# A change to a kernel

A Trainium2 kernel in raw Bass. Each change is traced through the code before it is run; then its result is given, and at the end why.

## The inputs

From the reference program:

~~~python
D_MODEL = 2048
BATCH = 1
SEQ = 256
DEPTH = 1
MEM_LEN = 256
MIX_W = D_MODEL
LRU_W = MIX_W // 4
LRU_BLOCKS = 4
LRU_CONV = 4
LRU_C = 8.0
ML_W = 3 * MIX_W // 8
ML_HEADS = 4
ML_DH = ML_W // ML_HEADS
ML_QKV_BLOCK = 4
ML_CONV = 4
ML_CHUNK = 128
MO_W = MIX_W - LRU_W - ML_W
MO_HEADS = 6
MO_DH = MO_W // MO_HEADS
MOBA_BLOCK = 256
MOBA_TOPK = 3
MOBA_Q_CHUNK = 16
XA_HEADS = 4
XA_DH = 128
XA_W = XA_HEADS * XA_DH
RMS_EPS = 1e-6
LN_EPS = 1e-5
NEG_INF = -1e30
SPLIT_SIZES = (LRU_W, LRU_W, ML_W, ML_W, ML_W, ML_HEADS, ML_HEADS, MO_W, MO_W, MO_W, MO_W)
IN_COLS = sum(SPLIT_SIZES)
SPLIT_POINTS = tuple(int(v) for v in np.cumsum(SPLIT_SIZES)[:-1])
DEPTH_2 = 2
GRID_W = 64
CTX_LEN = 256
N_MIXERS = 2
N_POOL_LAYERS = (DEPTH_2 + N_MIXERS - 1) // N_MIXERS
N_MLA_LAYERS = DEPTH_2 // N_MIXERS
POOL_WIDTH = D_MODEL
POOL_GROUPS = 4
POOL_GROUP_DIM = POOL_WIDTH // POOL_GROUPS
POOL_WINDOWS = (2, 4, 8, 16)
MLA_HEADS = 16
Q_LORA_RANK = 512
KV_LORA_RANK = 512
Q_BLOCK = 128
def setup_inputs(seed=0):
    out = dict(first_inputs(seed))
    for name, value in second_inputs(seed + 1).items():
        if name != "x":
            out[name + "_2"] = value
    return out
def setup_inputs(seed=0):
    import zlib
    import numpy as np
    out = dict(_drawn_inputs(seed))
    spreads = {}
    factors = {'mix_norm_g': 2.87,
     'lru_ba': 8.0,
     'lru_bx': 8.0,
     'ml_conv_b': 5.031,
     'ml_bi': 64.0,
     'ml_norm_g': 7.864,
     'xa_norm_g': 8.0,
     'mem_norm_g': 8.0,
     'ada_b_2': 3.274,
     'pool_b_grp_2': 8.0,
     'mla_q_norm_2': 3.429}
    for name, (base, spread) in spreads.items():
        noise = np.random.default_rng([zlib.crc32(name.encode()), seed]).standard_normal(out[name].shape)
        drawn = base * np.exp(spread * noise) if base else spread * noise
        out[name] = jnp.asarray(drawn.astype(out[name].dtype))
    for name, factor in factors.items():
        out[name] = (out[name] * factor).astype(out[name].dtype)
    return out
~~~

## The kernel

This version passes the check below. Parts that the changes do not touch are left out, as marked.

~~~python
from contextlib import ExitStack
import numpy as np
import concourse.bass as bass
from concourse import mybir
F32 = mybir.dt.float32
F32R = mybir.dt.float32r
ACT = mybir.ActivationFunctionType
ALU = mybir.AluOpType
AX = mybir.AxisListType
P = 128
T = 256
D = 2048
KD = D // P
GW = 512
KC = 4
# ... lines 16 to 18 left out
class Product:
    def __init__(self, name, w, chunks, groups, tiles, seqs, kind, k_groups=1, stride=GW, width=None, pack=None,
                 half=0, src="xs", dest=None, col0=0, korder=None, banks=8):
        self.name, self.w = name, w
        self.chunks = chunks
        self.groups = groups
        self.tiles = tiles
        self.seqs = seqs
        self.kind = kind
        self.stride = stride
        self.width = width or tiles * P
        self.pack = pack
        self.half = half
        self.src = src
        self.dest = dest
        self.col0 = col0
        self.korder = korder or list(range(chunks))
        self.banks = banks
        self.primed = 0
RINGS = {8: [0, 1, 2, 3, 5, 6, 7], 5: [0, 1, 2, 3, 7], 6: [0, 1, 2, 3, 6, 7], 4: [0, 1, 2, 3]}
def plan(steps):
    chunk = tile = turn = 0
    banks = 8
    count = {"dve": 0, "act": 0}
    last = {}
    for p in steps:
# ... lines 45 to 49 left out
        p.bank, p.bank_wait = {}, {}
        if p.banks != banks:
            turn, banks = 0, p.banks
        for i in range(p.groups):
            for n in range(p.tiles):
                if p.banks == 2:
                    bank = 2 * (i % 2) + n // 2
                    count[p.freed] += 1
                    p.bank[i, n], p.bank_wait[i, n] = bank, None if n % 2 else last.get(bank)
# ... lines 59 to 64 left out
                p.bank[i, n], p.bank_wait[i, n] = bank, last.get(bank)
# ... lines 66 to 86 left out
XAK, XAV = 32, 36
CT0 = 16
# ... lines 89 to 94 left out
class Steps:
    def __init__(self, sem, order):
        self.sem, self.order, self.done = sem, {key: n + 1 for n, key in enumerate(order)}, 0
        self.chain = None
    def inc(self, ins, *key):
        self.done += 1
        assert self.order[key] == self.done, (key, self.order[key], self.done)
        ins.then_inc(self.sem, 1)
        if self.chain:
            self.chain.wait_ge(self.sem, self.done)
    def wait(self, eng, *key):
        eng.wait_ge(self.sem, self.order[key])
def build(nc, a, out):
    w_in, w_out = a["w_in"][0], a["w_out"][0]
# ... lines 109 to 115 stand in the diff
    mixa = Product("mixa", w_out, 2, 4, 4, 1, "add1", half=1, dest=0, korder=[0, 1], banks=2)
    mixo = Product("mixo", w_out, 2, 4, 4, 1, "add1", half=1, dest=0, korder=[2, 3], banks=2)
    xq = Product("xq", wq, 4, 1, 4, 1, "root1", dest=40, banks=5)
    xo = Product("xo", wo, 1, 4, 4, 1, "add1", src="ps", dest=0, banks=6)
    pu = [Product(f"pu{g}", pw_in, 4, 1, 4, 2, "copy2", dest=("pool_u", g), col0=g * GW, banks=6) for g in range(4)]
    pg = [Product(f"pg{g}", a["pool_w_grp_2"][0][g], 1, 1, 4, 2, "grp", src="ps", dest=("y", 4 * g), banks=6) for g in range(4)]
    pgate = [Product(f"pgate{g}", pw_in, 4, 1, 4, 2, "gate2", dest=("y", 4 * g), col0=D + g * GW, banks=6) for g in range(4)]
    po = Product("po", pw_out, 4, 4, 4, 2, "gain2", src="mixed", dest=("y", 0), korder=[3, 2, 1, 0], banks=6)
    ckv = Product("ckv", mw_in, 4, 1, 4, 2, "copy2", dest=("y", 4), col0=GW, banks=6)
    kr = Product("kr", mw_in, 4, 1, 1, 2, "copy2", dest=("kr", 0), col0=2 * GW, width=64, pack="twice", banks=6)
    cq = Product("cq", mw_in, 4, 1, 4, 1, "copy1", dest=[32, 34, 36, 38], banks=6)
    GATES = [48 + 2 * k for k in range(8)] + [49 + 2 * k for k in range(8)]
    mg01 = Product("mg01", mw_in, 4, 2, 4, 1, "gate1", dest=GATES[0:8], col0=1088, banks=6)
    mg23 = Product("mg23", mw_in, 4, 2, 4, 1, "gate1", dest=GATES[8:16], col0=1088 + 2 * GW, banks=6)
    Q_SETS = [[44, 45, 46], [71, 72, 73]]
    KV_SETS = [[32, 34, 36, 38], [40, 67, 42, 69]]
    uq = [Product(f"uq{j}", mw_uq, 1, 1, 3, 1, "copy1", half=1, width=384, pack="heads", col0=384 * j, dest=Q_SETS[j % 2], banks=4)
          for j in range(8)]
    ukv = [Product(f"ukv{j}", mw_ukv, 1, 1, 4, 2, "copy2", src="ps", col0=GW * j, dest=KV_SETS[j % 2], banks=4) for j in range(8)]
    mo = Product("mo", mw_out, 4, 4, 2, 1, "token", width=GW, banks=4)
    pool_chain = [pu[3], pu[2], pg[3], pu[1], pg[2], pu[0], pg[1], pgate[3], pg[0], pgate[2], pgate[1], pgate[0], po]
    products = [kv, win_a, win_b, win_c, mixa, mixo, xq, xo] + pool_chain + [cq, mg01, ckv, kr, mg23]
    for j in range(8):
# ... lines 139 to 152 stand in the diff
            n = SPARSE[p].get(key[1:], 0) if p in SPARSE else ada.get(p, 0)
            UNITS[key] = list(range(unit, unit + n))
            unit += n
        if p is cq:
            assert unit == 160
    assert unit == 4 * 48
    ctx = ExitStack()
    with ctx:
# ... lines 161 to 165 left out
        def steps(name, order):
            st = Steps(sem(name), order)
            all_steps.append((name, st))
            return st
        BIG = sb("big", [P, NB, T])
        XS_AT = nc.sbuf_base
        XS = sb("operand", [P, KD, 2, 2 * T], F32R)
# ... lines 173 to 184 left out
        V, place, at = {}, {}, 0
# ... lines 186 to 192 left out
        MODS = sb("modulations", [P, 6, KD])
        SC = sb("silu_c", [P, 2, KD])
        ident = sb("ident", [P, P])
        ones = sb("ones", [P, P])
        RST = sb("rstd", [P, T])
        small = sb("small", [P, 64])
        EPS = small[:, 60:61]
        EPSLN = small[:, 61:62]
        EPSSQ = small[:, 62:63]
        PB = [ctx.enter_context(nc.psum_tensor(f"bank{i}", [P, 512], F32)) for i in range(8)]
        raw_ready = [[sem(f"raw_ready{n}{h}") for h in range(2)] for n in range(2)]
        hi_ready, lo_ready, chunk_done, tile_done = sem("hi_ready"), sem("lo_ready"), sem("chunk_done"), sem("tile_done")
        dve_freed, act_freed = sem("bank_freed_dve"), sem("bank_freed_act")
# ... lines 206 to 213 left out
        tr_done, tr_free = sem("transposed"), sem("transpose_moved")
        hf_ready, xh_ready, xs_ready = sem("normed"), sem("operand_high"), sem("operand_ready")
# ... lines 216 to 222 left out
        def sp_chunk(sp, p, i, j):
            c = p.chunk0 + p.chunks * i + j
            slot = c % 2
            cols = slice(p.col0 + p.stride * i, p.col0 + p.stride * i + p.width)
            for h in range(2):
                if c >= 2:
                    sp.wait_ge(lo_ready, 2 * (c - 2) + h + 1)
                row = (p.korder[j] * KC + 2 * h) * P
                src = p.w[row:row + 2 * P, cols].rearrange("(k p) n -> p k n", p=P)
                sp.dma_start(RAW[:, slot, 2 * h:2 * h + 2, 0:p.width], src).then_inc(raw_ready[slot][h], 16)
# ... lines 233 to 255 left out
        def act_high(act, p, i, j):
            c = p.chunk0 + p.chunks * i + j
            slot = c % 2
            for h in range(2):
                act.wait_ge(raw_ready[slot][h], 16 * (c // 2 + 1))
                if c >= 2:
                    act.wait_ge(chunk_done, 2 * (c - 2) + h + 1)
                ks = slice(2 * h, 2 * h + 2)
                for view in packed(p):
                    ins = nc.scalar.activation(view(HI[:, slot, ks, :], False), view(RAW[:, slot, ks, :], True), ACT.Copy)
                ins.then_inc(hi_ready, 1)
        def dve_low(dve, p, i, j):
            c = p.chunk0 + p.chunks * i + j
            slot = c % 2
            for h in range(2):
                dve.wait_ge(hi_ready, 2 * c + h + 1)
                ks = slice(2 * h, 2 * h + 2)
                for view in packed(p):
                    ins = nc.vector.tensor_sub(view(LO[:, slot, ks, :], False), view(RAW[:, slot, ks, :], True),
                                               view(HI[:, slot, ks, :], False).bitcast(F32))
                ins.then_inc(lo_ready, 1)
# ... lines 277 to 281 left out
        def dest_ap(p, i, n):
# ... lines 283 to 286 left out
            if isinstance(p.dest, tuple):
                where, t0 = p.dest
# ... lines 289 to 301 left out
        def act_evac(act, p, i, only=None):
            for n in range(p.tiles) if only is None else [only]:
                if p.kind == "copy1":
                    wait_tile(act, p, i, n)
                    nc.scalar.activation(dest_ap(p, i, n), PB[p.bank[i, n]][:, 0:T], ACT.Copy).then_inc(act_freed, 1)
                elif p.kind == "copy2":
# ... lines 308 to 310 left out
                    if p.dest[0] == "pool_u":
                        if p.dest[1] < 3:
                            act.wait_ge(split_lo, splits[f"pp{p.dest[1] + 1}"] + n + 1)
                        src = src.rearrange("p (s t) -> p s t", s=2)
                        d = d[:, :, 8:8 + T]
                    nc.scalar.activation(d, src, ACT.Copy).then_inc(act_freed, 1)
                elif p.kind == "grp":
# ... lines 318 to 321 left out
                    nc.scalar.activation(dest_ap(p, i, n), PB[p.bank[i, n]][:, :], ACT.Identity,
                                         bias=PBS[:, k:k + 1], scale=V["pool_s"][:, k:k + 1]).then_inc(act_freed, 1)
                elif p.kind == "gain2":
# ... lines 325 to 328 left out
                    for q in range(2):
                        nc.scalar.activation(d[:, q * T:(q + 1) * T], bank[:, q * T:(q + 1) * T], ACT.Copy,
                                             scale=MODS[:, 4 + q, k:k + 1])
                    if k >= 3:
                        po_dve.wait(act, "s", k - 2)
                    nc.scalar.activation(ACC2 if k == 0 else SQ2[k % 2], bank[:, :], ACT.Square).then_inc(act_freed, 1)
                elif p.kind == "gate1":
                    wait_tile(act, p, i, n)
                    nc.scalar.activation(dest_ap(p, i, n), PB[p.bank[i, n]][:, 0:T], ACT.Sigmoid).then_inc(gate_ready, 1)
                elif p.kind == "gate2":
# ... lines 339 to 343 left out
                    nc.scalar.activation(GT(p, n), PB[p.bank[i, n]][:, :], ACT.Sigmoid).then_inc(gate_ready, 1)
        def dve_evac(dve, p, i, only=None):
            for n in range(p.tiles) if only is None else [only]:
                d = dest_ap(p, i, n)
                if p.kind == "gate1":
                    dve.wait_ge(gate_ready, p.gate0 + p.tiles * i + n + 1)
                    nc.vector.tensor_tensor(d, d, PB[p.bank[i, n]][:, 0:T], ALU.mult).then_inc(dve_freed, 1)
                elif p.kind == "add1":
                    wait_tile(dve, p, i, n | 1 if p.banks == 2 else n)
# ... lines 353 to 359 stand in the diff
                    dve.wait_ge(dve_freed, p.free0 + n + 1)
                    nc.vector.tensor_tensor(d, GT(p, n), d, ALU.mult).then_inc(resid, 1)
        def dve_unit(dve, u):
            part, us = u % 8, u % 2
            dve.wait_ge(ada_loaded[us], 16 * (u // 2 + 1))
            if part == 0 and u >= 8:
                dve.wait_ge(ada_summed, u // 8)
            sides = 2 if u < 160 else 1
            for k in range(2):
                for v in range(sides):
                    if part == 0 and k == 0:
                        ins = nc.vector.tensor_scalar(ACC[:, v], ARAW[:, us, k], SC[:, v, 0:1], None, ALU.mult)
                    else:
                        dve.wait_ge(ada_link, links(u) + sides * k + v + 1 - sides)
                        ins = nc.vector.scalar_tensor_tensor(ACC[:, v], ARAW[:, us, k],
                                                             SC[:, v, 2 * part + k:2 * part + k + 1], ACC[:, v],
                                                             ALU.mult, ALU.add)
                    ins.then_inc(ada_link, 1)
        def dve_ada(dve, p, i, j):
            for u in UNITS[p.name, i, j]:
                dve_unit(dve, u)
# ... lines 381 to 397 left out
        def act_rows(act, turn, slabs):
            act.wait_ge(ada_summed, slabs)
            nc.scalar.activation(ROWS[turn], PB[4][0:48, :], ACT.Copy).then_inc(rows_moved, 1)
# ... lines 401 to 405 left out
        def pool_gate_rows(pool):
            pool.wait_ge(chunk_done, 2 * (mg23.chunk0 + mg23.chunks * mg23.groups))
            for q in range(4):
                bias = a["ada_b_2"][1:2, 2 * D + GW * q:2 * D + GW * (q + 1)]
                gain = a["post_norm_2"][1:2, GW * q:GW * (q + 1)]
                pool.dma_start(GATE_BIAS[q], halves(bias).to_broadcast([P, 2, T])).then_inc(gate_rows_in, 16)
# ... lines 412 to 426 left out
        def pe_block(pe, p, i, j, n, k):
            slot = (p.chunk0 + p.chunks * i + j) % 2
            bank = PB[p.bank[i, n]]
            kk = p.korder[j] * KC + k
            hi, lo = HI[:, slot, k, n * P:(n + 1) * P], LO[:, slot, k, n * P:(n + 1) * P]
            first, last = j == 0 and k == 0, j == p.chunks - 1 and k == KC - 1
# ... lines 433 to 445 left out
        def pe_chunk(pe, p, i, j, slab=None):
            c = p.chunk0 + p.chunks * i + j
            for h in range(2):
                pe.wait_ge(lo_ready, 2 * c + h + 1)
                for n in range(p.tiles):
                    if j == 0 and h == 0:
                        pe_bank(pe, p, i, n)
                    for k in (2 * h, 2 * h + 1):
                        ins = pe_block(pe, p, i, j, n, k)
                    if n == p.tiles - 1:
                        ins.then_inc(chunk_done, 1)
                    elif h == 1 and j == p.chunks - 1:
                        ins.then_inc(tile_done, 1)
            if slab is not None:
                pe_ada(pe, slab)
        def pe_half(pe, p, j, seq, tiles, last):
            c = p.chunk0 + j
            for h in range(2):
                pe.wait_ge(lo_ready, 2 * c + h + 1)
                for n in tiles:
                    if seq and h == 0:
                        pe_bank(pe, p, 0, n)
                    for k in (2 * h, 2 * h + 1):
                        slot, kk = c % 2, p.korder[j] * KC + k
# ... lines 470 to 497 left out
        def slab_after(p, i, j):
            done = [u // 8 for u in UNITS[p.name, i, j] if u % 8 == 7]
            return done[0] if done else None
        def sp_product(sp, p):
            for i in range(p.groups):
                for j in range(p.chunks):
                    sp_chunk(sp, p, i, j)
                    for u in UNITS[p.name, i, j]:
                        sp_unit(sp, u)
        PRIMED = {"front": [win_c], "cross": [xo]}
# ... lines 508 to 515 left out
        def act_product(act, p, former=None, last=True):
            for i in range(p.groups):
                for j in range(p.chunks):
                    if unprimed(p, i, j):
                        act_high(act, p, i, j)
                    if j == 0 and i:
                        act_evac(act, p, i - 1)
                    elif j == 0 and former:
# ... lines 524 to 534 stand in the diff
                for j in range(p.chunks):
                    if i == 0 and ready:
                        ready(pe, j)
                    pe_chunk(pe, p, i, j, slab_after(p, i, j))
        TOKT = {0: 32, 1: 48, 2: 48}
        XDEST = {0: CT0, 1: 0, 2: CT0}
        TURNED_BANK = {0: [5, 6], 1: [5, 6], 2: [6]}
# ... lines 542 to 546 left out
                sp.dma_start(tok(q)[:, :, cols], src[:, cols].rearrange("(a p) f -> p a f", p=P)).then_inc(tok_in[q][part], 16)
        def pe_turn(pe, q, kk):
            n, banks = 8 * q + kk, TURNED_BANK[q]
            pe.wait_ge(tok_in[q][kk // 2], 16)
            if n >= len(banks):
                pe.wait_ge(tr_free, n - len(banks) + 1)
            for s in range(4):
# ... lines 554 to 559 stand in the diff
            d = BIG[:, XDEST[q] + 2 * kk:XDEST[q] + 2 * kk + 2, :].rearrange("p k t -> p (k t)")
            nc.scalar.activation(d, PB[banks[kk % len(banks)]][:, :], ACT.Copy).then_inc(tr_free, 1)
        def src_tiles(n, k, count=1):
            t0, st = n["src"]
            if count == 1:
                return BIG[:, t0 + st * k, :]
            return BIG[:, t0 + st * k:t0 + st * (k + count - 1) + 1:st, :]
        def hf_tile(n, k):
            return BIG[:, n.get("work", HF0) + k % 4, :]
        def act_norm_high(act, n, first=0, last=None):
            for k in range(first, n["nk"] if last is None else last):
                act.wait_ge(hf_ready, n["hf0"] + k + 1)
                if n["shift"] is None:
                    nc.scalar.activation(n["dst"](k, 0), hf_tile(n, k), ACT.Copy).then_inc(xh_ready, 1)
                else:
                    nc.scalar.activation(n["dst"](k, 0), hf_tile(n, k), ACT.Identity, bias=n["shift"](k)).then_inc(xh_ready, 1)
        def dve_operand(dve, n, first, last):
            def low(k):
                dve.wait_ge(xh_ready, n["xh0"] + k + 1)
                hf, hi, lo = hf_tile(n, k), n["dst"](k, 0).bitcast(F32), n["dst"](k, 1)
                if n["shift"] is None:
                    nc.vector.tensor_sub(lo, hf, hi).then_inc(xs_ready, 1)
                else:
                    nc.vector.scalar_tensor_tensor(lo, hf, n["shift"](k), hi, ALU.add, ALU.subtract).then_inc(xs_ready, 1)
# ... lines 584 to 611 left out
        for name, n in norms.items():
            n["rst"] = own.get(name, RST[:, :])
        setup = steps("setup_dve", [("rows",), ("ones",), ("eps",), ("epsln",), ("epssq",), ("pick0",), ("pick1",), ("silu",)])
        sc_act, vec_turned = sem("silu_c_sigmoid"), sem("vectors_turned")
# ... lines 616 to 620 left out
        def dve_setup(dve):
            setup.inc(nc.vector.memset(VROW, 0.0), "rows")
            setup.inc(nc.vector.memset(ones[:, :], 1.0), "ones")
            setup.inc(nc.vector.memset(EPS, RMS_EPS), "eps")
            setup.inc(nc.vector.memset(EPSLN, LN_EPS), "epsln")
            setup.inc(nc.vector.memset(EPSSQ, RMS_EPS * RMS_EPS), "epssq")
# ... lines 627 to 641 stand in the diff
        def pe_front(pe):
            pe.wait_ge(ident_in, 16)
            for kk in range(8):
                pe_turn(pe, 0, kk)
            pe.wait_ge(vec_in[0], 16 * 12)
            pe.wait_ge(vec_in[1], 16 * 12)
# ... lines 648 to 675 stand in the diff
            s = nc.scalar.activation
            act.dma_start(ident[:, :], a["ident"]).then_inc(ident_in, 16)
# ... lines 678 to 712 stand in the diff
                    ins = s(HFX[q % 2][:, k, :], tile(4 * q + k), ACT.Copy, scale=V["mix_g"][:, 4 * q + k:4 * q + k + 1])
                front_act.inc(ins, "gx", q)
# ... lines 715 to 727 stand in the diff
            gained(2)
# ... lines 729 to 737 stand in the diff
                act.dma_start(spare(16 + n)[0:4, :], a["sel"][:, n * T:(n + 1) * T]).then_inc(sel_in, 16)
            act.dma_start(blockmask, a["blockmask"]).then_inc(blocks_in, 16)
            act.dma_start(mlmask, a["mlmask"]).then_inc(mask_in, 16)
            for n, w in enumerate(("ml_wq", "ml_wk", "ml_wv")):
                act.dma_start(MW[:, n], a[w][0].rearrange("(t g) i o -> (g i) t o", g=32)).then_inc(mw_in, 16)
            act_product(act, win_b, former=win_a)
            act_high(act, win_c, 0, 0)
        def dve_front(dve):
# ... lines 746 to 815 stand in the diff
        stages = {"pe": 0, "act": 0, "dve": 0}
        def stage_end(eng, me):
            stages[me] += 1
            eng.drain().then_inc(ends[me], 1)
            for other in ends:
                if other != me:
# ... lines 822 to 824 left out
        def dve_log1p(dve, st, y, t, z, z2, out_):
# ... lines 826 to 828 left out
            st.inc(v.reciprocal(t, t), "rec")
# ... lines 830 to 835 left out
            last = "h17"
            for c in (15, 13, 11, 9, 7, 5, 3):
                st.wait(dve, last)
                last = f"h{c}"
                st.inc(v.scalar_tensor_tensor(t, t, 1.0 / c, z2, ALU.add, ALU.mult), last)
            st.wait(dve, last)
# ... lines 842 to 861 left out
        def dve_conv(dve, st, first, src, dst, w, key):
            first.wait(dve, "c3", key)
            for j in (2, 1, 0):
                s = 3 - j
                if j < 2:
                    st.wait(dve, f"c{j + 1}", key)
# ... lines 868 to 871 left out
        def act_lru_tap(act, b):
            lru_tap.inc(nc.scalar.activation(xc(b), tile(LX + b), ACT.Identity, bias=V["lru_conv_b"][:, b:b + 1],
                                             scale=V["lru_conv_w"][:, 12 + b:13 + b]), "c3", b)
# ... lines 875 to 880 left out
            lru_dve.inc(v.scalar_tensor_tensor(sp4, spz, 2.0, spt, ALU.mult, ALU.add), "sp")
# ... lines 882 to 935 left out
        def act_split(act, name, k, src, dst):
            nc.scalar.activation(dst, src, ACT.Copy).then_inc(split_hi, 1)
# ... lines 938 to 957 left out
        def act_rates(act):
            s = nc.scalar.activation
            mg_dve.wait(act, "bm")
            mg_act.inc(s(rows(25).rearrange("p (c l) -> p c l", c=2), rB.rearrange("p (c l) -> p c l", c=2), ACT.Exp,
                         scale=-1.0), "em")
# ... lines 963 to 1051 left out
        def act_ml_tap(act, i):
            ml_tap.inc(nc.scalar.activation(UCT(i), tile(U + i), ACT.Identity, bias=V["ml_conv_b"][:, i:i + 1],
                                            scale=V["ml_conv_w"][:, 18 + i:19 + i]), "c3", i)
# ... lines 1055 to 1494 left out
        def act_attn(act, A):
# ... lines 1496 to 1502 left out
            for h in range(A.heads):
# ... lines 1504 to 1506 left out
                A.dve.wait(act, "nm", h)
# ... lines 1508 to 1539 left out
                st.inc(v.tensor_scalar(m[:, 0:2], m[:, 0:2], -scale_o, None, ALU.mult), "nm", h)
# ... lines 1541 to 1574 left out
        def pe_moba(pe, c):
# ... lines 1576 to 1610 left out
            if c == 0:
                pe.wait_ge(act_freed, win_c.free0 + 24)
# ... lines 1613 to 1629 left out
        def act_moba(act, c):
# ... lines 1631 to 1635 left out
            def exponentials(h):
                mb_dve.wait(act, "nm", h)
# ... lines 1638 to 1679 left out
                st.inc(v.tensor_scalar(mb_stat(h)[:, 0:2], mb_stat(h)[:, 0:2], -scale_o, None, ALU.mult), "nm", h)
# ... lines 1681 to 1712 left out
        def dve_mods(dve, l, turn):
# ... lines 1714 to 1716 left out
            for w in range(2):
                v.tensor_tensor(four_cols(MODS[:, 2 + w, :]), turned(turn)[:, w, 0:4, :], four_cols(V[f"ada_b{l}"][:, 0:16]), ALU.add).then_inc(md, 1)
                v.tensor_tensor(four_cols(MODS[:, w, :]), turned(turn)[:, w, 4:8, :], four_cols(V[f"ada_b{l}"][:, 16:32]), ALU.add).then_inc(md, 1)
                mdc[0] += 2
                dve.wait_ge(md, mdc[0])
                v.scalar_tensor_tensor(MODS[:, w, :], MODS[:, w, :], 1.0, V[f"pre{l}"], ALU.add, ALU.mult).then_inc(md, 1)
                mdc[0] += 1
        GFS = MODS[:, 4, :]
        def dve_final_gains(dve):
            v = nc.vector
            dve.wait_ge(md, mdc[0])
            v.tensor_tensor(MODS[:, 0, :], MODS[:, 0, :], V["final_g"], ALU.mult).then_inc(md, 1)
            v.tensor_tensor(GFS, V["final_g"], V["final_g"], ALU.mult).then_inc(md, 1)
            mdc[0] += 2
        def dve_gates(dve, l, turn):
# ... lines 1732 to 1734 left out
            for w in range(2):
                v.tensor_tensor(four_cols(MODS[:, 4 + w, :]), turned(turn)[:, w, 8:12, :], four_cols(V[f"ada_b{l}"][:, 32:48]), ALU.add).then_inc(md, 1)
                mdc[0] += 1
                dve.wait_ge(md, mdc[0])
                v.tensor_tensor(MODS[:, 4 + w, :], MODS[:, 4 + w, :], V[f"post{l}"], ALU.mult).then_inc(md, 1)
# ... lines 1740 to 1749 left out
        def pe_mixo(pe):
            def sums(i):
                for n in range(4):
                    mix_act.wait(pe, "s", 4 * i + n)
                    ins = pe.matmul(PB[5][:, 0:T], ones[:, :], SQM[n], start=i == 0 and n == 0, stop=i == 3 and n == 3)
                mix_pe.inc(ins, "s", i)
# ... lines 1756 to 1774 left out
            for j in range(4):
                mix_dve.wait(pe, "l", 4 * j + 3)
                pe_chunk(pe, xq, 0, j)
# ... lines 1778 to 1780 left out
                if j == 2:
                    sums(3)
        def act_mixo(act):
            s = nc.scalar.activation
            def operand(i):
                for n in range(4):
                    k = 4 * i + n
                    act.wait_ge(dve_freed, mixo.free0 + k + 1)
                    mix_act.inc(s(XS[:, k, 0, 0:T], tile(k), ACT.Copy, scale=V["xa_g"][:, k:k + 1]), "h", k)
                    if n == 0 and i:
                        mix_pe.wait(act, "s", i - 1)
                    mix_act.inc(s(SQM[n], tile(k), ACT.Square), "s", k)
            act.wait_ge(split_lo, splits["mo"] + 6)
            sp_turn(act, 2, a["ctx_2"][0])
            for c in range(8):
# ... lines 1796 to 1803 stand in the diff
                if c >= 6:
                    act.wait_ge(tr_free, 24)
                    for q in (2 * c - 12, 2 * c - 11):
                        ctx_act.inc(s(SQK[q], quarter(CT0, q), ACT.Square), "s", q)
                if i and j == 1:
                    operand(i - 1)
# ... lines 1810 to 1815 stand in the diff
                    ctx_act.inc(s(RXC, PB[6][:, 0:T], ACT.Sqrt, bias=EPS, scale=1.0 / D), "r")
                if j == 2:
                    act.wait_ge(chunk_done, 2 * (mixo.chunk0 + 8))
                    act_norm_high(act, norms["pre0c"], 0, 4)
                if j == 3:
                    act_norm_high(act, norms["pre0c"], 4, 8)
                    act.wait_ge(md, MODS0)
                    ctx_act.inc(s(GFS, GFS, ACT.Sqrt, bias=EPS), "gf")
                    mix_pe.wait(act, "s", 3)
                    root_act.inc(s(RST[:, :], PB[5][:, 0:T], ACT.Sqrt, bias=EPS, scale=1.0 / D), "r")
        def dve_mixo(dve):
            v = nc.vector
            def operand(i):
                for n in range(4):
                    k = 4 * i + n
                    mix_act.wait(dve, "h", k)
                    mix_dve.inc(v.scalar_tensor_tensor(XS[:, k, 1, 0:T], tile(k), V["xa_g"][:, k:k + 1],
                                                       XS[:, k, 0, 0:T].bitcast(F32), ALU.mult, ALU.subtract), "l", k)
# ... lines 1834 to 1858 left out
            ctx_dve.wait(dve, "rx")
# ... lines 1860 to 1863 left out
        def pe_xo(pe):
            def sums(i):
                for n in range(4):
                    xo_act.wait(pe, "s", 4 * i + n)
                    ins = pe.matmul(PB[5][:, 0:T], ones[:, :], SQM[n], start=i == 0 and n == 0, stop=i == 3 and n == 3)
                xo_pe.inc(ins, "s", i)
# ... lines 1870 to 1880 left out
        def act_xo(act):
            def squares(i):
                for n in range(4):
                    k = 4 * i + n
                    act.wait_ge(dve_freed, xo.free0 + k + 1)
                    if n == 0 and i:
                        xo_pe.wait(act, "s", i - 1)
                    xo_act.inc(nc.scalar.activation(SQM[n], tile(k), ACT.Square, scale=GFS[:, k:k + 1]), "s", k)
            nc.scalar.activation(small[:, 63:64], EPS, ACT.Sqrt).then_inc(root_table, 1)
# ... lines 1890 to 1921 left out
        PBS = small[:, 0:16]
        edges_in = sem("edge_factors_in")
        def GT(p, n):
            t0 = 32 if p is pgate[3] else 64
# ... lines 1926 to 1934 left out
        def dve_pool(dve, g, n):
# ... lines 1936 to 1953 left out
            last = "el"
            if g:
# ... lines 1956 to 1958 left out
                last = "er"
            st.wait(dve, last, g, n)
# ... lines 1961 to 1975 left out
        def act_gated(act, q):
            last = pg[0] if q == 3 else pgate[0]
            act.wait_ge(chunk_done, 2 * (last.chunk0 + last.chunks))
# ... lines 1979 to 1984 left out
        def act_pools(act):
            former = None
            for p in pool_chain[:-1]:
# ... lines 1988 to 2013 left out
                former = p
# ... lines 2015 to 2026 left out
            nc.scalar.activation(small[:, 63:64], EPS, ACT.Sqrt).then_inc(root_table, 1)
            act_high(act, cq, 0, 0)
            act_evac(act, po, po.groups - 1)
        def dve_pools(dve):
            former = None
            for p in pool_chain[:-1]:
# ... lines 2033 to 2078 left out
                former = p
# ... lines 2080 to 2102 left out
        def pe_pools(pe):
            for p in pool_chain:
# ... lines 2105 to 2107 left out
                if p is po:
                    ready = lambda e, j: e.wait_ge(split_lo, splits[f"py{po.korder[j]}"] + 4)
# ... lines 2110 to 2127 left out
        def dve_po_sum(dve, k):
            if k == 0:
                return
            dve.wait_ge(act_freed, po.free0 + k + 1)
            po_dve.inc(nc.vector.tensor_tensor(ACC2, ACC2, SQ2[k % 2], ALU.add), "s", k)
        yq = lambda s, q: BIG[:, YT0 + 8 * q + s:YT0 + 8 * q + s + 7:2, :]
        four = lambda r: r.unsqueeze(1).to_broadcast([P, 4, T])
# ... lines 2135 to 2142 left out
        def act_latents(act):
# ... lines 2144 to 2189 left out
            for i in range(2):
                for j in range(4):
# ... lines 2192 to 2198 left out
                    if i == 1 and j == 0:
                        act_evac(act, mg23, 0)
                        post_pe.wait(act, "kv")
# ... lines 2202 to 2208 left out
        def dve_latents(dve):
# ... lines 2210 to 2220 left out
            post_act.wait(dve, "rx")
# ... lines 2222 to 2266 left out
        def pe_latents(pe):
            xs = lambda n, k: pe.wait_ge(xs_ready, norms[n]["xs0"] + k)
            def sums(bank, src, c0=0):
                for k in range(4):
                    ins = pe.matmul(PB[bank][:, c0:c0 + T], ones[:, :], BIG[:, src + k, :], start=k == 0, stop=k == 3,
                                    skip_group_check=True)
                return ins
# ... lines 2274 to 2336 left out
        def dve_rope(dve, x, names, key):
# ... lines 2338 to 2340 left out
            st.wait(dve, names[1], *key)
# ... lines 2342 to 2346 left out
        before = lambda j, u, n: divmod(4 * j + u - n, 4)
# ... lines 2348 to 2432 left out
        def act_pairs(act):
            s = nc.scalar.activation
            def exponentials(a, u):
                m = AST[:, 2 * (u % 2):2 * (u % 2) + 2]
                la_dve.wait(act, "nm", a, u)
# ... lines 2438 to 2503 left out
                st.inc(v.tensor_scalar(m[:, 0:1], m[:, 0:1], -mla_scale, None, ALU.mult), "nm", a, u)
# ... lines 2505 to 2656 left out
        def dve_by_gates(dve, i, h):
            end_act.wait(dve, "q", i, h)
            cols = slice(GW * i, GW * (i + 1))
            nc.vector.tensor_tensor(halves(YT[:, h, cols]), halves(PB[mo.bank[i, h]][:, :]), GATE[i], ALU.mult).then_inc(dve_freed, 1)
        def dve_mo(dve):
# ... lines 2662 to 2669 left out
            for h in range(2):
# ... lines 2671 to 2675 left out
                dve.wait_ge(dve_freed, mo.free0 + 7 + h)
# ... lines 2677 to 2726 left out
        def _(dve):
# ... lines 2728 to 2730 left out
            stages_ = dict(front=dve_front, middle=dve_middle,
                           mixo=dve_mixo, cross=lambda e: dve_attn(e, xa_att), xo=dve_xo, latents=dve_latents, pairs=dve_pairs,
# ... lines 2733 to 2777 left out
~~~

## The check

Each version is built for the chip and then run in the instruction-level simulator with its race detector on. The run must end, and the outputs must be finite and agree with the reference within bounds. A version can fail by a data race, a semaphore race, a deadlock, NaN or inf, wrong values, a read of memory that it has not written, or a refusal by the build. The simulator fills memory that was never written with NaN and refuses most reads of bytes that still belong to an earlier tile.

## Change 1, to the kernel above

~~~diff
--- before.py
+++ after.py
@@ -109,7 +109,7 @@
     wq, wkv, wo = a["xa_wq"][0], a["xa_wkv"][0], a["xa_wo"][0]
     pw_in, pw_out = a["pool_w_in_2"][0], a["pool_w_out_2"][0]
     mw_in, mw_out, mw_uq, mw_ukv = a["mla_w_in_2"][0], a["mla_w_out_2"][0], a["mla_w_uq_2"][0], a["mla_w_ukv_2"][0]
-    kv = Product("kv", wkv, 4, 2, 4, 1, "copy1", half=1, dest=XAK, banks=5)
+    kv = Product("kv", wkv, 4, 2, 4, 1, "root1", half=1, dest=XAK, banks=5)
     win_a = Product("win_a", w_in, 4, 6, 4, 1, "copy1", dest=LX)
     win_b = Product("win_b", w_in, 4, 1, 3, 1, "copy1", dest=LX + 24, col0=6 * GW)
     win_c = Product("win_c", w_in, 4, 6, 4, 1, "copy1", dest=MIXED, col0=3336, banks=4)
@@ -139,14 +139,14 @@
         products += [uq[j], ukv[j]]
     products += [mo]
     plan(products)
-    ada = {win_a: 1, xo: 1, po: 2}
+    ada = {win_a: 1, xo: 1}
     ada.update({p: 1 for p in pu})
     ada.update({p: 2 for p in pg + pgate + uq + ukv})
-    SPARSE = {kv: {(0, 2): 1, (0, 3): 1, (1, 0): 1, (1, 1): 1},
-              win_c: {divmod(c, 4): n for c, n in ((3, 1), (7, 1), (8, 1), (9, 1), (10, 2), (11, 1), (12, 1), (15, 1),
+    SPARSE = {win_c: {divmod(c, 4): n for c, n in ((3, 1), (7, 1), (8, 1), (9, 1), (10, 2), (11, 1), (12, 1), (15, 1),
                                                    (21, 2), (22, 2), (23, 1))},
               mixa: {(i, j): 2 if (i, j) in ((0, 0), (3, 1)) else 1 for i in range(4) for j in range(2)},
-              mixo: {(i, j): 2 for i in range(4) for j in range(2)}}
+              mixo: {(i, j): 2 for i in range(4) for j in range(2)},
+              po: {(i, j): 3 if j == 3 else 2 for i in range(4) for j in range(4)}}
     UNITS, unit = {}, 0
     for p in products:
         for key in [(p.name, i, j) for i in range(p.groups) for j in range(p.chunks)]:
@@ -353,7 +353,7 @@
                     nc.vector.tensor_tensor(d, own_half(p, PB[p.bank[i, n]], n), d, ALU.add).then_inc(dve_freed, 1)
                 elif p.kind == "root1":
                     wait_tile(dve, p, i, n)
-                    nc.vector.tensor_tensor(d, PB[p.bank[i, n]][:, 0:T], RST[:, :], ALU.mult).then_inc(dve_freed, 1)
+                    nc.vector.tensor_tensor(d, PB[p.bank[i, n]][:, 0:T], RMEM if p is kv else RST[:, :], ALU.mult).then_inc(dve_freed, 1)
                 elif p.kind == "gate2":
                     dve.wait_ge(gate_ready, p.gate0 + n + 1)
                     nc.vector.tensor_tensor(GT(p, n), GT(p, n), PB[p.bank[i, n]][:, :], ALU.mult).then_inc(dve_freed, 1)
@@ -524,11 +524,13 @@
                         act_evac(act, former, former.groups - 1)
             if last:
                 act_evac(act, p, p.groups - 1)
-        def dve_product(dve, p):
+        def dve_product(dve, p, former=None):
             for i in range(p.groups):
                 for j in range(p.chunks):
                     if unprimed(p, i, j):
                         dve_low(dve, p, i, j)
+                    if former and i == 0 and j == 0:
+                        dve_evac(dve, former, former.groups - 1)
                     dve_ada(dve, p, i, j)
         def pe_product(pe, p, ready=None):
             for i in range(p.groups):
@@ -554,6 +556,11 @@
                 k, h = 2 * kk + s // 2, s % 2
                 ins = pe.transpose(PB[banks[kk % len(banks)]][:, s * P:(s + 1) * P], tok(q)[:, h, k * P:(k + 1) * P], ident[:, :])
             ins.then_inc(tr_done, 1)
+        def dve_turn(dve, q, kk):
+            banks = TURNED_BANK[q]
+            dve.wait_ge(tr_done, 8 * q + kk + 1)
+            d = BIG[:, XDEST[q] + 2 * kk:XDEST[q] + 2 * kk + 2, :].rearrange("p k t -> p (k t)")
+            nc.vector.tensor_copy(d, PB[banks[kk % len(banks)]][:, :]).then_inc(tr_free, 1)
         def act_turn(act, q, kk):
             banks = TURNED_BANK[q]
             act.wait_ge(tr_done, 8 * q + kk + 1)
@@ -627,15 +634,16 @@
             setup.inc(nc.vector.memset(PICK[:, :], 0.0), "pick0")
             setup.wait(dve, "pick0")
             setup.inc(nc.vector.memset(PICK[:, 47:48], 1.0), "pick1")
-        front_pe = steps("front_pe", [("m", q) for q in range(4)] + [("x", q) for q in range(4)])
+        front_pe = steps("front_pe", [("m",), ("x",)])
         root_table = sem("root_table")
-        front_act = steps("front_act_steps", [("m", q) for q in range(4)] + [("rm",)] + [("hm", q) for q in range(4)]
-                          + [("x", q) for q in range(4)] + [("gx", 0), ("gx", 1), ("rx",), ("hx", 0), ("hx", 1), ("gx", 2),
-                          ("gx", 3), ("hx", 2), ("hx", 3)])
-        front_dve = steps("front_dve_steps", [("pv",)] + [("gm", q) for q in range(4)] + [("rm",), ("nm", 0), ("nm", 1),
-                          ("lm", 0), ("lm", 1), ("nm", 2), ("nm", 3), ("lm", 2), ("lm", 3), ("rx",), ("nx", 0), ("nx", 1),
+        RMEM = tile(76)
+        front_act = steps("front_act_steps", [("hm", q) for q in range(4)] + [("m", q) for q in range(4)]
+                          + [("x", q) for q in range(4)] + [("rm",), ("gx", 0), ("gx", 1), ("rx",), ("hx", 0), ("hx", 1),
+                          ("gx", 2), ("gx", 3), ("hx", 2), ("hx", 3)])
+        front_dve = steps("front_dve_steps", [("pv",)] + [("lm", q) for q in range(4)] + [("rm",), ("rx",), ("nx", 0), ("nx", 1),
                           ("lx", 0), ("lx", 1), ("nx", 2), ("lx", 2), ("nx", 3), ("lx", 3)])
-        SQF = [BIG[:, 64:68, :], BIG[:, 68:72, :], BIG[:, 40:44, :], BIG[:, 44:48, :]]
+        SQM_F = [BIG[:, t0:t0 + 4, :] for t0 in (64, 68, 56, 60)]
+        SQX_F = [BIG[:, t0:t0 + 4, :] for t0 in (40, 44, 48, 52)]
         HFX = [BIG[:, 72:76, :], BIG[:, 68:72, :]]
         four_of = lambda t0, q: BIG[:, t0 + 4 * q:t0 + 4 * q + 4, :]
         operand_of = lambda half, q, part: XS[:, 4 * q:4 * q + 4, part, half * T:(half + 1) * T]
@@ -648,28 +656,30 @@
             for b in range(3):
                 ins = pe.transpose(PB[7][:, b * P:(b + 1) * P], VROW[:, b * P:(b + 1) * P], ident[:, :])
             ins.then_inc(vec_turned, 1)
-            def sums(key, q):
-                front_act.wait(pe, key, q)
-                for k in range(4):
-                    ins = pe.matmul(PB[0 if key == "m" else 5][:, 0:T], ones[:, :], SQF[q % 2 if key == "m" else q][:, k, :],
-                                    start=q == 0 and k == 0, stop=q == 3 and k == 3)
-                front_pe.inc(ins, key, q)
+            def sums(key, bank, squares):
+                for q in range(4):
+                    front_act.wait(pe, key, q)
+                    for k in range(4):
+                        ins = pe.matmul(PB[bank][:, 0:T], ones[:, :], squares[q][:, k, :],
+                                        start=q == 0 and k == 0, stop=q == 3 and k == 3)
+                front_pe.inc(ins, key)
             setup.wait(pe, "ones")
-            for q in range(4):
-                sums("m", q)
-            for kk in range(8):
-                pe_turn(pe, 1, kk)
             front_dve.wait(pe, "pv")
+            pe.wait_ge(tr_free, 8)
             for i in range(2):
                 for j in range(4):
                     if i == 0:
                         front_dve.wait(pe, "lm", j)
-                    pe_chunk(pe, kv, i, j, slab_after(kv, i, j))
-                    if (i, j) in ((0, 0), (0, 1)):
-                        if j == 0:
-                            pe.wait_ge(tr_free, 16)
-                        sums("x", 2 * j)
-                        sums("x", 2 * j + 1)
+                    pe_chunk(pe, kv, i, j)
+                    if i == 0 and j < 2:
+                        for kk in range(4 * j, 4 * j + 4):
+                            pe_turn(pe, 1, kk)
+                    if (i, j) == (0, 2):
+                        sums("m", 7, SQM_F)
+                    if (i, j) == (0, 3):
+                        pe.wait_ge(tr_free, 16)
+                        sums("x", 5, SQX_F)
+                        front_act.wait(pe, "rm")
             pe_product(pe, win_a, lambda e, j: front_dve.wait(e, "lx", j))
             pe_product(pe, win_b)
         def act_front(act):
@@ -678,35 +688,38 @@
             load_vectors(act, 0)
             setup.wait(act, "eps")
             s(small[:, 63:64], EPS, ACT.Sqrt).then_inc(root_table, 1)
-            for kk in range(8):
-                act_turn(act, 0, kk)
-                if kk % 2:
-                    q = kk // 2
-                    if q >= 2:
-                        front_pe.wait(act, "m", q - 2)
-                    act.wait_ge(tr_free, kk + 1)
-                    front_act.inc(s(SQF[q % 2], four_of(CT0, q), ACT.Square), "m", q)
+            def memory_high(q):
+                if q == 0:
+                    front_dve.wait(act, "pv")
+                act.wait_ge(tr_free, 2 * q + 2)
+                for k in range(4 * q, 4 * q + 4):
+                    ins = s(XS[:, k, 0, T:2 * T], tile(CT0 + k), ACT.Copy, scale=V["mem_g"][:, k:k + 1])
+                front_act.inc(ins, "hm", q)
+            def squares(key, q):
+                front_act.inc(s(SQM_F[q], four_of(CT0, q), ACT.Square) if key == "m" else s(SQX_F[q], four_of(0, q), ACT.Square),
+                              key, q)
+            memory_high(0)
             act_high(act, kv, 0, 0)
-            front_pe.wait(act, "m", 3)
-            front_act.inc(s(RST[:, :], PB[0][:, 0:T], ACT.Sqrt, bias=EPS, scale=1.0 / D), "rm")
-            for kk in range(2):
+            memory_high(1)
+            act_high(act, kv, 0, 1)
+            memory_high(2)
+            memory_high(3)
+            for kk in range(4):
                 act_turn(act, 1, kk)
+            squares("m", 0)
+            squares("m", 1)
+            act_high(act, kv, 0, 2)
+            for kk in range(4, 8):
+                act_turn(act, 1, kk)
+            squares("m", 2)
+            squares("m", 3)
+            act_high(act, kv, 0, 3)
+            act.wait_ge(tr_free, 16)
             for q in range(4):
-                front_dve.wait(act, "nm", q)
-                front_act.inc(s(operand_of(1, q, 0), four_of(CT0, q), ACT.Copy), "hm", q)
-                if q == 0:
-                    act_high(act, kv, 0, 1)
-                for kk in ((2, 3), (4, 5), (6, 7), ())[q]:
-                    act_turn(act, 1, kk)
-            front_dve.wait(act, "pv")
-            for v, name in enumerate(("c", "c_ctx")):
-                s(SC[:, v, :], V[name], ACT.Sigmoid).then_inc(sc_act, 1)
-            for q in range(4):
-                act.wait_ge(tr_free, 8 + 2 * q + 2)
-                front_act.inc(s(SQF[q], four_of(0, q), ACT.Square), "x", q)
+                squares("x", q)
+            front_pe.wait(act, "m")
+            front_act.inc(s(RMEM, PB[7][:, 0:T], ACT.Sqrt, bias=EPS, scale=1.0 / D), "rm")
             def gained(q):
-                if q == 1:
-                    front_pe.wait(act, "x", 3)
                 if q >= 2:
                     front_dve.wait(act, "lx", q - 2)
                 for k in range(4):
@@ -715,13 +728,13 @@
             def high(q):
                 front_dve.wait(act, "nx", q)
                 front_act.inc(s(operand_of(0, q, 0), HFX[q % 2], ACT.Copy), "hx", q)
-            act_high(act, kv, 0, 2)
+            act_high(act, kv, 1, 0)
             gained(0)
-            act_high(act, kv, 0, 3)
             gained(1)
+            front_pe.wait(act, "x")
             front_act.inc(s(RST[:, :], PB[5][:, 0:T], ACT.Sqrt, bias=EPS, scale=1.0 / D), "rx")
-            act_high(act, kv, 1, 0)
-            act_evac(act, kv, 0)
+            for v, name in enumerate(("c", "c_ctx")):
+                s(SC[:, v, :], V[name], ACT.Sigmoid).then_inc(sc_act, 1)
             high(0)
             high(1)
             act_high(act, kv, 1, 1)
@@ -729,9 +742,9 @@
             gained(3)
             act_high(act, kv, 1, 2)
             high(2)
+            act_high(act, kv, 1, 3)
             high(3)
-            act_high(act, kv, 1, 3)
-            act_product(act, win_a, former=kv, last=False)
+            act_product(act, win_a, last=False)
             act.dma_start(LW[:, 0:4], a["lru_wa"][0].rearrange("g i o -> i g o")).then_inc(lw_in, 16)
             act.dma_start(LW[:, 4:8], a["lru_wx"][0].rearrange("g i o -> i g o")).then_inc(lw_in, 16)
             for n in range(2):
@@ -746,70 +759,64 @@
             v, st = nc.vector, front_dve
             four = RST[:, :].unsqueeze(1).to_broadcast([P, 4, T])
             dve_setup(dve)
+            for kk in range(8):
+                dve_turn(dve, 0, kk)
             dve.wait_ge(vec_turned, 1)
             st.inc(v.tensor_copy(PV[:, :], PB[7][:, 0:3 * P]), "pv")
             st.wait(dve, "pv")
-            for q in range(4):
-                front_act.wait(dve, "m", q)
+            def memory_low(q):
+                front_act.wait(dve, "hm", q)
                 for k in range(4 * q, 4 * q + 4):
-                    ins = v.tensor_scalar(tile(CT0 + k), tile(CT0 + k), V["mem_g"][:, k:k + 1], None, ALU.mult)
-                st.inc(ins, "gm", q)
+                    ins = v.scalar_tensor_tensor(XS[:, k, 1, T:2 * T], tile(CT0 + k), V["mem_g"][:, k:k + 1],
+                                                 XS[:, k, 0, T:2 * T].bitcast(F32), ALU.mult, ALU.subtract)
+                st.inc(ins, "lm", q)
+            def normed(q):
+                front_act.wait(dve, "gx", q)
+                st.wait(dve, "rx")
+                st.inc(v.tensor_tensor(HFX[q % 2], HFX[q % 2], four, ALU.mult), "nx", q)
+            def low(q):
+                front_act.wait(dve, "hx", q)
+                st.inc(v.tensor_sub(operand_of(0, q, 1), HFX[q % 2], operand_of(0, q, 0).bitcast(F32)), "lx", q)
+            memory_low(0)
             dve_low(dve, kv, 0, 0)
-            def normed(key, q):
-                if key == "x":
-                    front_act.wait(dve, "gx", q)
-                    st.wait(dve, "rx")
-                else:
-                    st.wait(dve, "rm")
-                x = four_of(CT0, q) if key == "m" else HFX[q % 2]
-                st.inc(v.tensor_tensor(x, x, four, ALU.mult), "n" + key, q)
-            def low(key, q):
-                front_act.wait(dve, "h" + key, q)
-                x, half = (four_of(CT0, q), 1) if key == "m" else (HFX[q % 2], 0)
-                st.inc(v.tensor_sub(operand_of(half, q, 1), x, operand_of(half, q, 0).bitcast(F32)), "l" + key, q)
+            memory_low(1)
+            dve_low(dve, kv, 0, 1)
+            memory_low(2)
+            memory_low(3)
+            dve_low(dve, kv, 0, 2)
+            dve_low(dve, kv, 0, 3)
             front_act.wait(dve, "rm")
-            st.inc(v.reciprocal(RST[:, :], RST[:, :]), "rm")
-            normed("m", 0)
-            normed("m", 1)
-            low("m", 0)
-            dve_low(dve, kv, 0, 1)
-            low("m", 1)
-            normed("m", 2)
-            normed("m", 3)
-            low("m", 2)
-            dve_low(dve, kv, 0, 2)
-            low("m", 3)
+            st.inc(v.reciprocal(RMEM, RMEM), "rm")
+            dve_low(dve, kv, 1, 0)
+            st.wait(dve, "rm")
+            dve_evac(dve, kv, 0)
+            front_act.wait(dve, "rx")
+            st.inc(v.reciprocal(RST[:, :], RST[:, :]), "rx")
+            normed(0)
+            normed(1)
+            dve_low(dve, kv, 1, 1)
+            low(0)
+            low(1)
+            dve_low(dve, kv, 1, 2)
+            normed(2)
+            low(2)
             dve.wait_ge(sc_act, 2)
             setup.inc(v.tensor_tensor(SC[:, :, :], SC[:, :, :], PV[:, CCOL:CCOL + 32].rearrange("p (v k) -> p v k", v=2),
                                       ALU.mult), "silu")
             assert place["c"] == CCOL and place["c_ctx"] == CCOL + 16
+            dve_low(dve, kv, 1, 3)
+            normed(3)
+            low(3)
             setup.wait(dve, "silu")
-            dve_ada(dve, kv, 0, 2)
-            dve_low(dve, kv, 0, 3)
-            dve_ada(dve, kv, 0, 3)
-            front_act.wait(dve, "rx")
-            st.inc(v.reciprocal(RST[:, :], RST[:, :]), "rx")
-            dve_low(dve, kv, 1, 0)
-            normed("x", 0)
-            normed("x", 1)
-            low("x", 0)
-            dve_ada(dve, kv, 1, 0)
-            dve_low(dve, kv, 1, 1)
-            low("x", 1)
-            dve_ada(dve, kv, 1, 1)
-            dve_low(dve, kv, 1, 2)
-            normed("x", 2)
-            low("x", 2)
-            normed("x", 3)
-            low("x", 3)
-            dve_low(dve, kv, 1, 3)
-            dve_product(dve, win_a)
+            dve_product(dve, win_a, former=kv)
             dve_product(dve, win_b)
             dve_low(dve, win_c, 0, 0)
         def sp_front(sp):
             sp_turn(sp, 0, a["mem"][0])
+            sp_chunk(sp, kv, 0, 0)
             sp_turn(sp, 1, a["x"][0])
-            sp_product(sp, kv)
+            for c in range(1, 8):
+                sp_chunk(sp, kv, *divmod(c, 4))
             sp_product(sp, win_a)
             sp_product(sp, win_b)
         ends = {"pe": sem("stage_end_pe"), "act": sem("stage_end_act"), "dve": sem("stage_end_dve")}
@@ -1796,8 +1803,6 @@
                 i, j = divmod(c, 2)
                 if c:
                     act_high(act, mixo, i, j)
-                if c == 7:
-                    act_rows(act, 0, 8)
                 if 2 <= c <= 5:
                     act_turn(act, 2, 2 * c - 4)
                     act_turn(act, 2, 2 * c - 3)
@@ -1810,6 +1815,7 @@
             for j in range(4):
                 act_high(act, xq, 0, j)
                 if j == 0:
+                    act_rows(act, 0, 8)
                     operand(3)
                 if j == 1:
                     ctx_pe.wait(act, "s", 3)
~~~

### Trace

1. Hunks in order.
- `kv` becomes `root1`: its evacuation moves from Act to DVE, so `dve_freed`/`act_freed` bases are recomputed by `plan`.
- ADA units leave `kv` and go to `po` (2,2,2,3 per group).
- `root1` multiplies by `RMEM` (tile 76) for `kv`.
- `dve_product` gains `former`. New `dve_turn` reads banks 5/6, writes BIG 16..31 and increments `tr_free`.
- Step lists are rewritten. `SQM_F` is tiles 64, 68, 56, 60; `SQX_F` is 40, 44, 48, 52.
- `pe_front`, `act_front`, `dve_front` and `sp_front` are reordered; sums "m" go to bank 7, "x" to bank 5.
- `act_rows(act, 0, 8)` moves from mixo chunk 7 to xq j == 0.

2. Unit totals. Counts are win_a 24, win_c 1+1+1+1+2+1+1+1+2+2+1 = 14, mixa 10, mixo 16, xo 4, pu 16, pg 8, pgate 32, po 4·9 = 36. The sum is 160 at `cq`, meeting `assert unit == 160`. The old count was 4 + 124 + 32. The later 32 units are unchanged, giving 192.

3. Step order. Act performs hm0..3, m0,m1, m2,m3, x0..3, rm, gx0, gx1, rx, hx0, hx1, gx2, gx3, hx2, hx3, equal to the list. DVE performs pv, lm0..3, rm, rx, nx0, nx1, lx0, lx1, nx2, lx2, nx3, lx3, equal too. PE performs m, x. The `inc` assertions hold.

4. Can `tr_free` be met by mixed increments? DVE supplies 1..8. PE executes `pe.wait_ge(tr_free, 8)` before any turn of q = 1, and Act increments only after `tr_done` 9. Act's `memory_high(q)` waits for 2, 4, 6, 8, all supplied by DVE. The two producers are ordered.

5. Bank 7. The vector transposes are copied out before "pv", which PE awaits. Sums "m" follow chunk 2. Act reads the bank for "rm". kv's ring is [0,1,2,3,7], so group 0 takes 0..3 and group 1 takes 7,0,1,2. PE runs `front_act.wait(pe, "rm")` before chunk 4, so bank 7 is not overwritten early.

6. Bank 5. Sums "x" wait for `tr_free` 16, so no turned tile remains. win_a waits for lx0, which follows hx0, nx0, the DVE "rx" and the Act read. Bank 6 is empty after the same 16. Banks 0..3 of group 0 are read by `dve_evac(dve, kv, 0)` while PE first writes bank 7; banks 0,1,2 have `bank_wait`.

7. Tile overlaps. tok(0) is 32..47 and tok(1) is 48..63. Is `SQM_F[2]` at 56 written while transposes read tok(1)? Act has passed `act_turn(act, 1, 7)`, waiting for `tr_done` 16, so all reads are done. `SQX_F` at 40..55 comes after `tr_free` 16. `HFX[1]` (68..71) overwrites `SQM_F[1]` after `front_pe.wait(act, "m")`. kv results in 32..39 arrive after tok(0) is read. Tile 76 is past `HFX[0]` (72..75); its hidden aliases cannot be checked.

8. New operands. `memory_high` writes XS with a per-partition scale; `memory_low` forms x·g − hi, the same legal shape as `dve_mixo`. `V["mem_g"]` is guarded by "pv" on both engines. `dve_turn` copies one PSUM source to SBUF. The root1 product has one PSUM input and SBUF `RMEM`.

9. Values. The old path computed W(g·x·r); the new one computes (W·g·x)·r. r depends on the token, which is the free axis of the bank, and the ones matmul gives every partition the sum. CT0 stays raw, so squares match the former ones. `RMEM` is reciprocated after Act "rm", then `st.wait(dve, "rm")` precedes the evacuation. That wait is needed, as the Trainium skill's VectorE page says the DRAIN does not make a same-engine read after write safe.

10. Front progress. Chunk 0: SP issues it before x; Act high needs raw, DVE low follows, PE needs lm0. PE then turns x 0..3; Act evacuates them before `act_high(kv,0,2)`, which needs chunk 0 done. Chunk 1, turns 4..7: turn 4 needs `tr_free` 11, which Act supplies after only chunk 0. Chunk 2: DVE low(0,2), sums "m" after m3. Chunk 3: `act_high(kv,0,3)` needs chunk 1. Sums "x" need x3, which Act does without PE. "rm" needs only "m".

11. Second half. `act_high(kv,1,0)` needs chunk 2; DVE lows (1,0), then evacuates. Act `gained(2)` needs lx0, which DVE reaches after low(1,1), already fed by `act_high(kv,1,1)`. `act_high(kv,1,2)` precedes `high(2)`, whose nx2 follows `dve_low(kv,1,2)`. `act_high(kv,1,3)` precedes `high(3)`. `sc_act` is raised before high(0), so DVE's wait closes; "silu" is awaited before the first unit in win_a.

12. Last evacuation. `dve_product(dve, win_a, former=kv)` lows win_a (0,0) first, whose high needs chunk 6 only, then evacuates group 1. PE's win_a tiles wait on those frees and nothing in DVE's path waits on win_a. `SC` and `ada_link` start at u = 0 in win_a as `links(u)` expects.

13. Rows of slab 7. mixo now holds units 48..63, so unit 63 falls at chunk 7, against chunk 5 before. Act reaches `act_rows` after `act_high(xq,0,0)`, which needs mixo chunk 6. PE can finish chunk 7 and its slab meanwhile. `operand(3)` comes after and is not needed by the slab. PE's row transposes are in unprinted lines.

14. Units straddling slabs in po. It starts at 124: groups 124-132, 133-141, 142-150, 151-159. Chunk (1,1) holds 135,136 and (3,0) holds 151,152. Unit 136 waits for `ada_summed` 17, raised by PE after the same chunk. Does PE need DVE beyond this? At (1,1) no new bank is opened. At (3,0) tiles need po tile 9 freed by Act, which waits for `po_dve` sum 7. That sum needs tile 7's evacuation, which Act performs at (2,0). The exact DVE placement of sums is unprinted; group 1 sums before (3,0) closes it. No slab has two ends in one chunk, so `done[0]` loses nothing.

15. Middle slabs. Unit 95, the end of the layer-0 gates, moves from pgate3 chunk 0 to chunk 2. The `act_rows` call for it lies in unprinted lines. A call between those two points would hang, but no printed line shows one. The last slab before `cq` still ends at unit 159 in po (3,3).

16. Weighing. No fault follows from printed lines. The riskiest new access is bank 7 shared by sums "m" and kv group 1, closed by `front_act.wait(pe, "rm")`. The remaining exposure is a hang from shifted slabs in hidden pool or mixo code. The forecast is a pass.

Verdict before the run: it passes the check (chance of passing: 75 in 100).

### Result

The version passed the check. It also gave the right result on a Trainium2 chip.

## Why change 1 passed

A near version deadlocked:

~~~text
DeadlockException: Deadlock detected!
simulate(): machine quiescent with 43 timeline(s) still parked — deadlock:
  core 0 I-1259: parked on SemWait { wait: SyncWait { sync_type: semaphore, id: 106, ant_name: Some("chunk_done"), wait_mode: sem_ge_imm, wait_value: Some(328), wait_reg: None }, receive_overhead_ns: 8 }
  core 0 I-1400: parked on SemWait { wait: SyncWait { sync_type: semaphore, id: 150, ant_name: Some("front_dve_steps"), wait_mode: sem_ge_imm, wait_value: Some(14), wait_reg: None }, receive_overhead_ns: 8 }
[cut]
~~~

From that version to this one:

~~~diff
--- before.py
+++ after.py
@@ -743,6 +743,6 @@
             act_high(act, kv, 1, 2)
             high(2)
+            act_high(act, kv, 1, 3)
             high(3)
-            act_high(act, kv, 1, 3)
             act_product(act, win_a, last=False)
             act.dma_start(LW[:, 0:4], a["lru_wa"][0].rearrange("g i o -> i g o")).then_inc(lw_in, 16)
~~~

The easiest place to break is the interleaving of Act and DVE on the last kv chunk and the last x group. DVE issues `dve_low(dve, kv, 1, 3)` before `normed(3)`, and the low part waits for `hi_ready` from `act_high(act, kv, 1, 3)`. Act's `high(3)` waits for DVE's ("nx", 3). Act must therefore issue `act_high(act, kv, 1, 3)` before `high(3)`, and this version does.

The near version has the two lines the other way round. Act stops in `high(3)` and never issues the high part. DVE stops in `dve_low` and never reaches `normed(3)`. In the `front_dve` list pv is 1, lm 2 to 5, rm 6, rx 7, nx0 8, nx1 9, lx0 10, lx1 11, nx2 12, lx2 13 and nx3 14. The message's `front_dve_steps` wait for 14 is exactly that wait. The other printed wait, `chunk_done` for 328, equals 2 · 164, the end of `mg23`, which is the wait in `pool_gate_rows`. It is a consequence. DVE's own parked wait is in the cut part. The deciding rule comes from the code: each engine's program runs in order, and a wait needs its increment to be reachable.

The trace in hindsight. Step 11 decided it with "`act_high(kv,1,3)` precedes `high(3)`", the very order that the near version reverses. It states the order but does not spell out the cycle that the order avoids, and step 16 ranks bank 7 as riskiest instead. Recounted: 160 units before `cq`, `tr_free` 11 for turn 4, unit 63 at mixo chunk 7, and po starting at unit 124. Steps 7, 13, 14 and 15 left doubts on unprinted lines: aliases of tile 76, the row transposes, the placement of the po sums, and the later `act_rows` call. The passing run settles these for the simulator, and the correct chip result shows no harm there.

To carry over. When work is reordered on two engines that feed each other, write both instruction orders side by side and check every pair of opposite waits, here `hi_ready` against the ("nx", 3) step, for a cycle.
